# A change to a kernel

A Trainium2 kernel in Tile. Each change is traced through the code before it is run; then its result is given, and at the end why.

## The inputs

From the reference program:

~~~python
D_MODEL = 1024
BATCH = 1
SEQ = 1024
DEPTH = 2
CTX_LEN = 256
GRID_W = 64
NORM_EPS = 1e-6
D_MIX = D_MODEL
RG_WIDTH = D_MIX // 4
SSD_WIDTH = D_MIX // 4
DA_WIDTH = D_MIX - RG_WIDTH - SSD_WIDTH
RG_HEADS = 4
RG_BLOCK = RG_WIDTH // RG_HEADS
RG_CONV = 4
RG_C = 8.0
SSD_HEADDIM = 64
SSD_HEADS = SSD_WIDTH // SSD_HEADDIM
SSD_GROUPS = 2
SSD_STATE = 64
SSD_CONV = 4
SSD_CHUNK = 128
SSD_XBC = SSD_WIDTH + 2 * SSD_GROUPS * SSD_STATE
DA_HEADS = 4
DA_HEAD_DIM = DA_WIDTH // (2 * DA_HEADS)
DA_V_DIM = 2 * DA_HEAD_DIM
ROPE_BASE = 10000.0
Q_BLOCK = 128
D_FF = ((8 * D_MODEL + 3 * 256 - 1) // (3 * 256)) * 256
IN_SIZES = (RG_WIDTH, RG_WIDTH, SSD_WIDTH, SSD_XBC, 2 * SSD_HEADS, DA_WIDTH, DA_WIDTH, DA_HEADS * DA_V_DIM)
D_IN = sum(IN_SIZES)
IN_OFFSETS = tuple(int(v) for v in np.cumsum(IN_SIZES)[:-1])
kernel_name = "hybrid_rglru_ssd_diffattn_dit_block"
F32 = jnp.float32
~~~

The reference program's inputs, by name, type and shape:

~~~text
x: float32 [1, 1024, 1024]
c: float32 [1, 1024]
ctx: float32 [1, 256, 1024]
c_ctx: float32 [1024]
w_mod: float32 [2, 1024, 6144]
b_mod: float32 [2, 6144]
norm1_g: float32 [2, 1024]
w_in: float32 [2, 1024, 2824]
rg_conv_w: float32 [2, 4, 256]
rg_conv_b: float32 [2, 256]
rg_w_a: float32 [2, 2, 4, 64, 64]
rg_b_a: float32 [2, 2, 256]
rg_w_x: float32 [2, 2, 4, 64, 64]
rg_b_x: float32 [2, 2, 256]
rg_lambda: float32 [2, 2, 256]
ssd_conv_w: float32 [2, 4, 512]
ssd_conv_b: float32 [2, 512]
ssd_dt_bias: float32 [2, 2, 4]
ssd_a_log: float32 [2, 2, 4]
ssd_d: float32 [2, 4]
ssd_norm_g: float32 [2, 256]
da_lambda: float32 [2, 4, 64]
da_subln_g: float32 [2, 128]
w_out: float32 [2, 1024, 1024]
norm2_g: float32 [2, 1024]
w_gate: float32 [2, 1024, 2816]
w_up: float32 [2, 1024, 2816]
w_down: float32 [2, 2816, 1024]
final_norm_g: float32 [1024]
~~~

## The kernel

This version passes the check below. Parts that the changes do not touch are left out, as marked.

~~~python
import math
from contextlib import ExitStack
import concourse.bass as bass
import concourse.tile as tile
from concourse import mybir
from concourse._compat import with_exitstack
F32 = mybir.dt.float32
F32R = mybir.dt.float32r
AF = mybir.ActivationFunctionType
ALU = mybir.AluOpType
AX = mybir.AxisListType
P = 128
DM = 1024
KD = 8
NCX = 256
NLAT = 1024
T = NCX + NLAT
DEPTH = 2
DFF = 2816
NF = DFF // P
EPS = 1e-6
RAWB, SPLB, ADAB = 2, 3, 2
TAILQ = 2
BLK = {"c": (0, 256), "a": (256, 512), "b": (768, 512)}
C_RGX, C_RGG, C_Z, C_XBC, C_DT, C_Q, C_K, C_V = 0, 256, 512, 768, 1280, 1288, 1800, 2312
LN_EXP = "natural_log_exp_and_others"
GAP = 3
LAT0 = NCX + GAP
PADW = NCX + GAP + NLAT + GAP
CVW = NCX + GAP + NLAT
SEGS = ((0, 0, 256), (256, LAT0, 512), (768, LAT0 + 512, 512))
R_BMOD, R_N1, R_N2, R_RCW, R_RCB, R_RBA, R_RBX, R_RLAM = 0, 48, 56, 64, 72, 74, 78, 82
R_SCW, R_SCB, R_SNG, R_SUB, NROW = 86, 102, 106, 108, 109
@with_exitstack
def kernel_body(ctx: ExitStack, tc: tile.TileContext, I, out, dbg=None):
    nc = tc.nc
    sy = nc.sync
    dve = nc.vector
    act = nc.scalar
    pool = nc.gpsimd
    pe = nc.tensor
    const = ctx.enter_context(tc.tile_pool(name="const", bufs=1))
    wp = ctx.enter_context(tc.tile_pool(name="wp", bufs=1))
    tmp = ctx.enter_context(tc.tile_pool(name="tmp", bufs=6))
    uid = [0]
    def nm(s):
        uid[0] += 1
        return f"{s}{uid[0]}"
    def open_pool(name, bufs=1, space=None, side=None):
        kw = {} if space is None else {"space": space}
        if side is not None:
            kw["side"] = side
        return tc.alloc_tile_pool(name=nm(name), bufs=bufs, reuse_waits="tile", **kw)
    PS = [None]
    def open_banks(n):
        PS[0] = open_pool("ps", n, bass.MemoryType.PSUM)
    def close_banks():
        PS[0].release()
    def bank(shape):
        return PS[0].tile(shape, F32, tag="b", name=nm("b"))
    def t2k(shape, dt=F32):
        return tmp.tile(shape, dt, tag="t", name=nm("t"))
    def mm3(o, wh, wl, xh, xl, first, last):
        pe.matmul(o, wh, xh, start=first, stop=False)
        pe.matmul(o, wh, xl, start=False, stop=False)
        pe.matmul(o, wl, xh, start=False, stop=last)
    rr = {}
    def turn(key, seq):
        rr[key] = rr.get(key, -1) + 1
        return seq[rr[key] % len(seq)]
    def split(hi, lo, src, lo_eng=None):
        act.copy(hi, src)
        (lo_eng or dve).tensor_tensor(lo, src, hi.bitcast(F32), ALU.subtract)
    def weave(dep, fill):
        need = 0
        for more in dep:
            need += more
            while need > 0:
                got = next(fill, None)
                if got is None:
                    break
                need -= got
    def run(gen):
        for _ in gen:
            pass
    def chain(*gens):
        for g in gens:
            yield from g
    def alternate(*gens):
        gens = list(gens)
        while gens:
            for g in list(gens):
                got = next(g, None)
                if got is None:
                    gens.remove(g)
                else:
                    yield got
    class Weights:
        def __init__(self):
            self.specs, self.raw, self.out = [], {}, {}
            self.i = self.nd = self.ns = 0
        def add(self, parts, shape, eng=None, scale=None):
            self.specs.append((parts, shape, eng, scale))
        def dma(self):
            while self.nd < len(self.specs) and self.nd < self.ns + RAWB:
                parts, shape = self.specs[self.nd][:2]
                t = wp.tile(shape, F32, tag="raw", name=nm("wr"), bufs=RAWB)
                for dst, src in parts:
                    sy.dma_start(t if dst is None else t[dst], src)
                self.raw[self.nd] = t
                self.nd += 1
        def prepare(self, upto):
            while self.ns < min(upto, len(self.specs)):
                self.dma()
                _, shape, eng, scale = self.specs[self.ns]
                t = self.raw.pop(self.ns)
                hi = wp.tile(shape, F32R, tag="hi", name=nm("wh"), bufs=SPLB)
                lo = wp.tile(shape, F32R, tag="lo", name=nm("wl"), bufs=SPLB)
                if scale is None:
                    split(hi, lo, t, turn("w", (dve, dve, pool)) if eng is None else eng)
                else:
                    act.activation(hi, t, AF.Copy, scale=scale)
                    dve.scalar_tensor_tensor(lo, t, scale, hi.bitcast(F32), ALU.mult, ALU.subtract)
                self.out[self.ns] = (hi, lo)
                self.ns += 1
            self.dma()
        def get(self):
            self.prepare(self.i + 1)
            self.i += 1
            return self.out.pop(self.i - 1)
        def ahead(self, n=1):
            self.prepare(self.i + n)
    W = Weights()
    def cols(w, c0, n=P):
        return w[:, c0:c0 + n].rearrange("(k p) f -> p k f", p=P)
    def preload(name):
        return tc.keep_in_program_order(act.preload_act_table_set(name))
    open_banks(7)
    hf = open_pool("hf", side="right")
    h = hf.tile([P, KD, T], F32, name=nm("h"))
    st0 = open_pool("st0", side="right")
    stx = open_pool("stx")
    XT0 = {}
    def load_in(i):
        src = I["ctx"][0, i * P:(i + 1) * P, :] if i < 2 else I["x"][0, (i - 2) * P:(i - 1) * P, :]
        XT0[i] = stx.tile([P, DM], F32, name=nm("xt"))
        sy.dma_start(XT0[i], src)
    def tr_in(i):
        for q in range(2):
            ps = bank([P, 4, P])
            for j in range(4):
                pe.transpose(ps[:, j, :], XT0[i][:, (4 * q + j) * P:(4 * q + j + 1) * P], ident)
            (dve.tensor_copy if q else act.copy)(h[:, 4 * q:4 * q + 4, i * P:(i + 1) * P], ps)
    load_in(0)
    load_in(1)
    cr = const.tile([16, P], F32, name="cr")
    ident = const.tile([P, P], F32, name="ident")
# ... lines 158 to 160 left out
    cm = const.tile([P, 2, P], F32, name="cm")
# ... lines 162 to 164 left out
    M_LE, M_GE = cm[:, 0, :], cm[:, 1, :]
    gtr = const.tile([P, P], F32R, name="gtr")
    ltr = const.tile([P, P], F32R, name="ltr")
    ohr = const.tile([P, 2, P], F32R, name="ohr")
    oh = t2k([P, 2, P])
    ones = const.tile([P, P], F32, name="ones")
    epsc = const.tile([P, 1], F32, name="epsc")
# ... lines 172 to 193 left out
    cst = const.tile([P, KD, 32], F32, name="cst")
# ... lines 195 to 205 left out
    modT = [const.tile([P, 2, 48], F32, name=nm("mod")) for _ in range(DEPTH)]
    A1 = [const.tile([P, 2, 8], F32, name=nm("A1")) for _ in range(DEPTH)]
    A2 = [const.tile([P, 2, 8], F32, name=nm("A2")) for _ in range(DEPTH)]
    ADA = {"dma": 0, "i": 0}
    ADA_STEPS = [(l, g, half, k) for l in range(DEPTH) for g in range(3) for half in range(2) for k in range(KD)]
    def adaln_dma(upto, pl=None):
        while ADA["dma"] < min(upto, len(ADA_STEPS)):
            l, g, half, k = ADA_STEPS[ADA["dma"]]
            t = (pl or wp).tile([P, 4, 256], F32, tag="ada", name=nm("aw"), bufs=12 if pl else ADAB)
            src = I["w_mod"][l][k * P:(k + 1) * P, 2048 * g:2048 * (g + 1)].rearrange("p (j n) -> p j n", j=4)
            sy.dma_start(t, src[:, :, 256 * half:256 * half + 256])
            ADA["w", ADA["dma"]] = t
            ADA["dma"] += 1
    def adaln_step(upto, pl=None):
# ... lines 220 to 226 left out
        if k == 0:
            ADA[0] = PS[0].tile([P, 256], F32, tag="ada", name=nm("ada"), bufs=1)
        ps = ADA[0]
# ... lines 230 to 248 left out
    def sect(l, i, b, d):
        v = 1 if b == "c" else 0
        return modT[l][:, v, 8 * i + d:8 * i + d + 1]
    def dram(shape, name):
        return tc.dram_tile(shape, F32, name=nm(name))
    def norm_add(acc, h, b, d):
        s0, n = BLK[b]
        if d == 0:
            act.activation(acc, h[:, d, s0:s0 + n], AF.Square)
        else:
            sq = t2k([P, n])
            act.activation(sq, h[:, d, s0:s0 + n], AF.Square)
            dve.tensor_tensor(acc, acc, sq, ALU.add)
    def new_acc(b):
        return tmp.tile([P, BLK[b][1]], F32, tag="nacc", name=nm("nacc"), bufs=1)
    def norm(h, b, A, Sh, x, acc=None, pl=None):
        s0, n = BLK[b]
        ps = bank([P, n])
        if pl is None:
            pe.matmul(ps, ones, acc, start=True, stop=True)
            rstd = tmp.tile([P, n], F32, tag="nrs", name=nm("nrs"), bufs=1)
        else:
            for d in range(KD):
                sq = t2k([P, n])
                act.activation(sq, h[:, d, s0:s0 + n], AF.Square)
                pe.matmul(ps, ones, sq, start=(d == 0), stop=(d == KD - 1))
            rstd = pl.tile([P, n], F32, name=nm("nrs")) if b == "b" else tmp.tile([P, n], F32, tag={"c": "nacc", "a": "nrs"}[b], name=nm("nrs"), bufs=1)
            yield 0
        act.activation(rstd, ps, AF.Ln, scale=1.0 / DM, bias=epsc)
        act.activation(rstd, rstd, AF.Exp, scale=-0.5)
        yield 0
        if callable(x):
            x = x()
        for d in range(KD):
            t = t2k([P, n])
            if d % 2:
                dve.scalar_tensor_tensor(t, h[:, d, s0:s0 + n], A(d), rstd, ALU.mult, ALU.mult)
                act.activation(x[0][:, d, :], t, AF.Identity, bias=Sh(d))
                dve.scalar_tensor_tensor(x[1][:, d, :], t, Sh(d), x[0][:, d, :].bitcast(F32), ALU.add, ALU.subtract)
            else:
                pool.tensor_tensor(t, h[:, d, s0:s0 + n], rstd, ALU.mult)
                act.activation(x[0][:, d, :], t, AF.Identity, scale=A(d), bias=Sh(d))
                act.activation(t, t, AF.Identity, scale=A(d), bias=Sh(d))
                dve.tensor_tensor(x[1][:, d, :], t, x[0][:, d, :].bitcast(F32), ALU.subtract)
            yield 1.2
    def norm1(l, h, b, x, acc=None, pl=None):
        v = 1 if b == "c" else 0
        return norm(h, b, lambda d: A1[l][:, v, d:d + 1], lambda d: sect(l, 0, b, d), x, acc, pl)
    def norm2(l, h, b, x, acc=None):
        v = 1 if b == "c" else 0
        return norm(h, b, lambda d: A2[l][:, v, d:d + 1], lambda d: sect(l, 3, b, d), x, acc)
    def new_x(xp, b):
        n = BLK[b][1]
        return (xp.tile([P, KD, n], F32R, tag="xh" + b, name=nm("xh")),
                xp.tile([P, KD, n], F32R, tag="xl" + b, name=nm("xl")))
    def proj(w, X, b):
        n = BLK[b][1]
        ps = bank([P, n])
        for k in range(KD):
            mm3(ps, w[0][:, k, :], w[1][:, k, :], X[b][0][:, k, :], X[b][1][:, k, :], k == 0, k == KD - 1)
        W.ahead()
        return ps
    def ptime(b):
        return BLK[b][1] * 24 * 0.417e-3
    def unit(X, blks, evac, done=None, ada=0):
        w = W.get()
        for b in blks:
            evac(b, proj(w, X, b))
            adaln_step(ada)
            yield ptime(b)
        if done is not None:
            done()
    def silu2(dst, ps):
        t = t2k([P, ps.shape[-1]])
        act.activation(t, ps, AF.Tanh, scale=0.5)
        dve.scalar_tensor_tensor(dst, t, 1.0, ps, ALU.add, ALU.mult)
    for l in range(DEPTH):
        last = l == DEPTH - 1
        w_in = I["w_in"][l]
        def wcol(w, c0, eng=None, scale=None):
            W.add([(None, cols(w, c0))], [P, KD, P], eng, scale)
# ... lines 330 to 342 left out
        for hd in range(4):
            wcol(w_in, C_K + hd * P, dve)
            wcol(w_in, C_Q + hd * P, None, 0.125)
        for b in ("ab" if last else "cab"):
            for d in range(KD):
                wcol(I["w_out"][l], d * P)
        for fp in range(NF // 2):
# ... lines 350 to 352 left out
            for fi in range(2):
                f = 2 * fp + fi
                W.add([(None, I["w_down"][l][f * P:(f + 1) * P, :])], [P, DM])
    hD = dram([P, KD, T], "hD")
    prm_rows = [stx.tile([NROW, P], F32, name=nm("pr")) for _ in range(DEPTH)]
    rows = ((R_BMOD, "b_mod", "(r p) -> r p"), (R_N1, "norm1_g", "(r p) -> r p"), (R_N2, "norm2_g", "(r p) -> r p"),
# ... lines 359 to 363 left out
    def load_row(n):
        for _ in range(n):
            if small:
                l, r0, name, how = small.pop(0)
                src = I[name][l].rearrange(how, p=P)
                sy.dma_start(prm_rows[l][r0:r0 + src.shape[0], :], src)
# ... lines 370 to 377 left out
    def stats(b):
        s0, n = BLK[b]
        for i in range(s0 // P, (s0 + n) // P):
            tr_in(i)
        next(pend[b])
        next(pend[b])
    preload(LN_EXP)
    X = {}
    pend = {b: norm1(0, h, b, lambda b=b: X[b], None, st0) for b in "cab"}
    stats("c")
    for _ in range(4):
        adaln_step(16, stx)
    stats("a")
    for l in range(DEPTH):
        ps = bank([P, P])
        pe.transpose(ps[:, 0:NROW], prm_rows[l], ident[0:NROW, 0:NROW])
        t = const.tile([P, NROW], F32, name=nm("prm"))
# ... lines 395 to 403 left out
    stats("b")
    sy.dma_start(hD, h)
    stx.release()
    xp = open_pool("x")
    for b in "cab":
        X[b] = new_x(xp, b)
    run(pend["c"])
    run(pend["a"])
    for l in range(DEPTH):
        b8 = const.tile([P, 2, 8], F32, name=nm("b8"))
# ... lines 414 to 418 left out
        dk = const.tile([P, 2], F32, name=nm("dk"))
# ... lines 420 to 426 left out
        lw = const.tile([P, 4], F32, name=nm("lw"))
# ... lines 428 to 436 left out
    for l in range(DEPTH):
        t = prmT[l]
        d = {}
        half = const.tile([P, NROW], F32, name=nm("hf"))
        dve.tensor_scalar(half, t, 0.5, None, ALU.mult)
        d["half"] = half
        ca = const.tile([P, 2, 4], F32, name=nm("ca"))
# ... lines 444 to 450 left out
        gs = const.tile([P, 1], F32, name=nm("gs"))
        dve.tensor_scalar(gs, t[:, R_SUB:R_SUB + 1], 1.0 - lam_init, None, ALU.mult)
        d["gs"] = gs
        par.append(d)
    pend = pend["b"]
    for l in range(DEPTH):
        last = l == DEPTH - 1
        pt = prmT[l]
        half = par[l]["half"]
        ca = par[l]["ca"]
        ob = "ab" if last else "cab"
        mixD = [dram([P, T], "mix") for _ in range(8)]
        qD = [dram([P, T], "q") for _ in range(4)]
# ... lines 464 to 470 left out
        for n_, s_ in (("raw", [P, 10, 8]), ("dt", [P, 10, 8]), ("a", [P, 10, 8]), ("ah", [P, 10, 8]), ("al", [P, 10, 8]),
                       ("w", [P, 2, 10, 4]), ("dec", [P, 10, 4])):
            dtp[n_] = dtpool.tile(s_, F32, name=nm("dt" + n_))
        adhr = dtpool.tile([P, 10, 8], F32R, name=nm("adhr"))
        rgp = [open_pool("rg0"), None]
        def rgt(tag, bufs=1, w=CVW):
            return rgp[0 if tag in ("pad", "xc", "G") else 1].tile([P, w], F32, tag=tag, name=nm(tag), bufs=bufs)
        def conv_unit(wcol, bcol, cw, then, tag="cv"):
# ... lines 479 to 482 left out
            def evac(b, ps):
                s0, n = BLK[b]
                o = 2 + (s0 if b == "c" else s0 + GAP)
                act.copy(pad[:, o:o + n], ps)
            def done():
                cv = rgt(tag)
                act.activation(cv, pad[:, 0:CVW], AF.Identity, scale=cw[:, wcol(0):wcol(0) + 1], bias=cw[:, bcol:bcol + 1])
                for j in range(1, 4):
                    dve.scalar_tensor_tensor(cv, pad[:, j:j + CVW], cw[:, wcol(j):wcol(j) + 1], cv, ALU.mult, ALU.add)
                then(cv)
            return unit(X, "cab", evac, done)
        RGS = {}
        def rgx_unit(ch):
            return conv_unit(lambda j: R_RCW + 2 * j + ch, R_RCB + ch, pt, lambda cv: RGS.__setitem__(("x", ch), cv), "xc")
        def rgg_unit(ch):
            G = rgt("G")
            RGS["g", ch] = G
            def evac(b, ps):
                s0, n = BLK[b]
                o = s0 if b == "c" else s0 + GAP
                act.activation(G[:, o:o + n], ps, AF.Gelu_apprx_tanh)
            return unit(X, ob, evac)
        def xbc_unit(c4):
            def then(cv):
                t = rgt("ct")
                act.activation(t, cv, AF.Tanh)
                dve.scalar_tensor_tensor(t, t, 1.0, cv, ALU.add, ALU.mult)
                sy.dma_start(xbcD[:, c4, 0:NCX], t[:, 0:NCX])
                sy.dma_start(xbcD[:, c4, NCX:T], t[:, LAT0:CVW])
            return conv_unit(lambda j: R_SCW + 4 * j + c4, R_SCB + c4, half, then)
        def z_unit(c2):
            def evac(b, ps):
                s0, n = BLK[b]
                zt = t2k([P, n])
                silu2(zt, ps)
                sy.dma_start(zD[:, c2, s0:s0 + n], zt)
            return unit(X, ob, evac)
        def rglru(ch):
            xc = RGS["x", ch]
            G = RGS["g", ch]
            bd = {}
            for d in range(2):
                for wi, wn in enumerate(("rg_w_a", "rg_w_x")):
                    t = rgt(f"bd{d}{wi}", 1, P)
                    pool.memset(t, 0.0)
                    for hh in range(2):
                        sy.dma_start(t[64 * hh:64 * hh + 64, 64 * hh:64 * hh + 64], I[wn][l, d, 2 * ch + hh])
                    bd[d, wi] = t
            H = []
            yield 4
            for d in range(2):
                R, IX, A, Q = rgt("R"), rgt("I"), rgt("A"), rgt("Q")
                pool.memset(R[:, NCX:LAT0], 0.0)
                pool.memset(IX[:, NCX:LAT0], 0.0)
                for wi, dst, rb in ((0, R, R_RBA), (1, IX, R_RBX)):
                    for _, o, n in SEGS:
                        ps = bank([P, n])
                        pe.matmul(ps, bd[d, wi], xc[:, o:o + n], start=True, stop=True)
                        act.activation(dst[:, o:o + n], ps, AF.Tanh, scale=0.5, bias=half[:, rb + 2 * d + ch:rb + 2 * d + ch + 1])
                cc = 2 * d + ch
                yield 2.5
                act.activation(A, R, AF.Exp, scale=ca[:, 0, cc:cc + 1], bias=ca[:, 0, cc:cc + 1])
                act.activation(R, R, AF.Tanh, scale=ca[:, 1, cc:cc + 1], bias=ca[:, 1, cc:cc + 1])
                pool.tensor_tensor(Q, A, A, ALU.mult)
                yield 2.5
                dve.scalar_tensor_tensor(IX, IX, 1.0, xc, ALU.add, ALU.mult)
                yield 2.5
                dve.scalar_tensor_tensor(Q, Q, 1.0, R, ALU.add, ALU.mult)
                act.activation(Q, Q, AF.Sqrt)
                yield 2.5
                dve.scalar_tensor_tensor(IX, Q, 0.5, IX, ALU.mult, ALU.mult)
                hd = rgt("H") if d == 0 else R
                rev = (lambda a: a) if d == 0 else (lambda a: a[:, ::-1])
                dve.tensor_tensor_scan(rev(hd[:, 0:NCX]), rev(A[:, 0:NCX]), rev(IX[:, 0:NCX]), 0.0, ALU.mult, ALU.add)
                he = hd[:, NCX - 1:NCX] if d == 0 else hd[:, 0:1]
                yield 2.5
                dve.tensor_tensor_scan(rev(hd[:, LAT0:CVW]), rev(A[:, LAT0:CVW]), rev(IX[:, LAT0:CVW]), he, ALU.mult, ALU.add)
                H.append(hd)
                yield 2.5
            for s0, o, n in ((0, 0, NCX), (NCX, LAT0, NLAT)):
                if last and s0 == 0:
                    continue
                pool.tensor_tensor(H[0][:, o:o + n], H[0][:, o:o + n], H[1][:, o:o + n], ALU.add)
                pool.tensor_tensor(H[0][:, o:o + n], H[0][:, o:o + n], G[:, o:o + n], ALU.mult)
                sy.dma_start(mixD[ch][:, s0:s0 + n], H[0][:, o:o + n])
        def v_half(hv):
            w4 = [W.get(), W.get()]
            n = 256 if hv else 264
            for j in range(10):
                b = "c" if j < 2 else ("a" if j < 6 else "b")
                o = j * P - BLK[b][0]
                ps = bank([P, n])
                for k in range(KD):
                    mm3(ps, X[b][0][:, k, o:o + P], X[b][1][:, k, o:o + P],
                        w4[k // 4][0][:, k % 4, :], w4[k // 4][1][:, k % 4, :], k == 0, k == KD - 1)
                W.ahead()
                vt = t2k([P, 256])
                act.copy(vt, ps[:, 0:256])
                if hv == 0:
                    dve.tensor_copy(dtp["raw"][:, j, :], ps[:, 256:264])
                else:
                    adaln_step(ada0)
                sy.dma_start(vD[j * P:(j + 1) * P, 256 * hv:256 * hv + 256], vt)
                yield 2.65
        u = alternate(rgx_unit(0), rgg_unit(0))
        weave(pend, g_lim(u, 4))
        run(u)
        if l == 0:
            st0.release()
        hf.release()
        rgp[1] = open_pool("rg1")
        def lazy(*fs):
            for f in fs:
                yield from f()
        weave(rglru(0), f1 := lazy(*[(lambda c=c: xbc_unit(c)) for c in (2, 3, 0, 1)]))
        run(f1)
        run(rgx_unit(1))
        run(rgg_unit(1))
        weave(rglru(1), f2 := lazy(lambda: v_half(0), lambda: z_unit(0), lambda: z_unit(1)))
        run(f2)
        dtraw, dtv, adt, adh, adl, wdt, dec = (dtp[k] for k in ("raw", "dt", "a", "ah", "al", "w", "dec"))
        def ssd(sp):
            def st(shape, tag, bufs=1, dt=F32, p=sp):
                return p.tile(shape, dt, tag=tag, name=nm(tag), bufs=bufs)
            dve.tensor_tensor(dtraw, dtraw, bc8[l][:, 0:1, :].to_broadcast([P, 10, 8]), ALU.add)
            softplus(dtv.rearrange("p j c -> p (j c)"), dtraw.rearrange("p j c -> p (j c)"), [P, 80])
            dve.tensor_tensor(adt, dtv, bc8[l][:, 1:2, :].to_broadcast([P, 10, 8]), ALU.mult)
            act.copy(adhr, adt)
            act.copy(adh, adhr.bitcast(F32))
            dve.tensor_tensor(adl, adt, adh, ALU.subtract)
            yield 5
            pw = bank([P, 2, 10, 4])
            pe.matmul(pw[:, 0], gtr.bitcast(F32), adt[:, :, 0:4], start=True, stop=True)
            pe.matmul(pw[:, 1], ltr.bitcast(F32), adt[:, :, 4:8], start=True, stop=True)
            act.activation(wdt, pw, AF.Exp)
            for d in range(2):
                dve.tensor_tensor(wdt[:, d], wdt[:, d], dtv[:, :, 4 * d:4 * d + 4], ALU.mult)
            pd = bank([P, 10, 4])
            pe.matmul(pd, ohr.bitcast(F32)[:, 0, :], adt[:, :, 0:4], start=True, stop=False)
            pe.matmul(pd, ohr.bitcast(F32)[:, 1, :], adt[:, :, 4:8], start=False, stop=True)
            act.activation(dec, pd, AF.Exp)
            Hent = st([P, 10, 256], "He")
            pool.memset(Hent[0:64, 0, :], 0.0)
            pool.memset(Hent[64:128, 1, :], 0.0)
            XIN, XT, BWS, OTH = {}, {}, {}, {}
            def load_x(j):
                XIN[j] = st([P, 4, P], "xin", 4)
                sy.dma_start(XIN[j], xbcD[:, :, j * P:(j + 1) * P])
            def x_tok(j, n):
                ps = bank([P, n, P])
                for i in range(n):
                    pe.transpose(ps[:, i, :], XIN[j][:, i, :], ident)
                XT[j] = st([P, n, P], "xt", 3)
                act.copy(XT[j], ps)
            pa = open_pool("ssda")
            Sall = pa.tile([P, 10, 256], F32, name=nm("Sall"))
            load_x(0)
            load_x(1)
            for it in range(12):
                if it < 10:
                    if it + 2 < 10:
                        load_x(it + 2)
                    x_tok(it, 3)
                if 0 <= it - 2 < 10:
                    j = it - 2
                    ps = bank([P, 4, 64])
                    for hh in range(4):
                        pe.matmul(ps[:, hh, :], BWS[j][:, hh, :, :].rearrange("p d n -> p (d n)"),
                                  XT[j][:, hh // 2, 64 * (hh % 2):64 * (hh % 2) + 64], start=True, stop=True)
                    act.copy(Sall[:, j, :].rearrange("p (h q) -> p h q", h=4), ps)
                if 0 <= it - 1 < 10:
                    j = it - 1
                    BW = st([P, 4, 2, 64], "BW", 2, p=pa)
                    BWS[j] = BW
                    bv = XT[j][:, 2, :].rearrange("p (g n) -> p g n", g=2)
                    for d in range(2):
                        for g in range(2):
                            pool.tensor_tensor(BW[:, 2 * g:2 * g + 2, d, :],
                                               bv[:, g:g + 1, :].to_broadcast([P, 2, 64]),
                                               wdt[:, d, j, 2 * g:2 * g + 2][:, :, None].to_broadcast([P, 2, 64]), ALU.mult)
                yield 2.2
            orders = (list(range(10)), [1, 0] + list(range(9, 1, -1)))
            for s in range(9):
# ... lines 666 to 672 left out
                if s % 3 == 2:
                    yield 2.6
            pa.release()
            pb = open_pool("ssdb")
            cbd = []
            for i in range(2):
                t = pb.tile([P, 2, P], F32, name=nm("cbd"))
                pool.memset(t, 0.0)
                cbd.append(t)
            js = list(range(2 if last else 0, 10))
            nj = len(js)
            def b0(j):
                load_x(j)
                t0 = j * P
                Cd = st([P, 2, P], "Cd", 3, p=pb)
                csrc = xbcD[:, 3, t0:t0 + P].rearrange("(g n) t -> n g t", n=64)
                sy.dma_start(Cd[0:64], csrc)
                sy.dma_start(Cd[64:128], csrc)
                cb = cbd[j % 2]
                sy.dma_start(cb[0:64, 0, :], xbcD[0:64, 3, t0:t0 + P])
                sy.dma_start(cb[64:128, 1, :], xbcD[64:128, 3, t0:t0 + P])
                OTH["Cd", j] = Cd
            def b1(j):
                x_tok(j, 2)
                gp = bank([P, 2, P])
                pe.matmul(gp, XIN[j][:, 2, :], cbd[j % 2], start=True, stop=True)
                OTH["gp", j] = gp
                for d in range(2):
                    mk = (M_LE, M_GE)[d][:, None, :].to_broadcast([P, 4, P])
                    for n_, sc in (("amh", adh), ("aml", adl)):
                        t = st([P, 4, P], f"{n_}{d}", 1, F32R, p=pb)
                        pool.tensor_tensor(t, mk, sc[:, j, 4 * d:4 * d + 4][:, :, None].to_broadcast([P, 4, P]), ALU.mult)
                        OTH[n_, d, j] = t
            def b2(j):
                E = []
# ... lines 708 to 720 left out
                CE = st([P, 4, P], "CE", 1, p=pb)
# ... lines 722 to 733 left out
                    dve.tensor_tensor(E[0][:, 2 * g:2 * g + 2, :], E[0][:, 2 * g:2 * g + 2, :], gp[:, g:g + 1, :].to_broadcast([P, 2, P]), ALU.mult)
                OTH["M", j], OTH["CE", j] = E[0], CE
            def b3(j):
                t0 = j * P
                zt = st([P, 2, P], "z", 2, p=pb)
                sy.dma_start(zt, zD[:, :, t0:t0 + P])
                y = st([P, 2, P], "y", 2, p=pb)
                yp = bank([P, 2, 2, P])
                for g in range(2):
                    pe.matmul(yp[:, g], XT[j][:, g, :], OTH["M", j][:, 2 * g:2 * g + 2, :], start=True, stop=False)
                    pe.matmul(yp[:, g], Hent[:, j, P * g:P * g + P], OTH["CE", j][:, 2 * g:2 * g + 2, :], start=False, stop=True)
                for g in range(2):
                    for hh in range(2):
                        r = slice(64 * hh, 64 * hh + 64)
                        dve.scalar_tensor_tensor(y[r, g, :], XIN[j][r, g, :], dsk[l][r, g:g + 1], yp[r, g, hh, :], ALU.mult, ALU.add)
                dve.scalar_tensor_tensor(y, y, 0.5, zt, ALU.mult, ALU.mult)
                sq = st([P, 2, P], "sq", 1, p=pb)
                act.activation(sq, y, AF.Square)
                OTH["y", j], OTH["sq", j] = y, sq
            def b4(j):
                y = OTH["y", j]
                np_ = bank([P, 2, P])
                pe.matmul(np_, ones, OTH["sq", j], start=True, stop=True)
                rs = st([P, 2, P], "rs", 1, p=pb)
                act.activation(rs, np_, AF.Ln, scale=1.0 / P, bias=epsc)
                act.activation(rs, rs, AF.Exp, scale=-0.5)
                for g in range(2):
                    dve.scalar_tensor_tensor(y[:, g, :], y[:, g, :], pt[:, R_SNG + g:R_SNG + g + 1], rs[:, g, :], ALU.mult, ALU.mult)
                    sy.dma_start(mixD[2 + g][:, j * P:(j + 1) * P], y[:, g, :])
            b0(js[0])
            for it in range(nj + 3):
                if it + 1 < nj:
                    b0(js[it + 1])
                if 0 <= it - 3 < nj:
                    b4(js[it - 3])
                if 0 <= it - 2 < nj:
                    b3(js[it - 2])
                yield 2.6
                if 0 <= it - 1 < nj:
                    b2(js[it - 1])
                if it < nj:
                    b1(js[it])
                yield 2.6
            pb.release()
        def qk_unit(hd, isq):
            dst = (qD if isq else kD)[hd]
            def evac(b, ps):
                s0, n = BLK[b]
                y = t2k([P, n])
                if b == "c":
                    act.copy(y, ps)
                else:
                    o = s0 - NCX
                    rt = t2k([P, n])
                    dve.stream_shuffle(rt, ps, [i ^ 16 for i in range(32)])
                    dve.tensor_tensor(y, ps, cosT[:, o:o + n], ALU.mult)
                    pool.tensor_tensor(rt, rt, sinT[:, o:o + n], ALU.mult)
                    dve.tensor_tensor(y, y, rt, ALU.add)
                sy.dma_start(dst[:, s0:s0 + n], y)
            yield from unit(X, "ab" if (isq and last) else "cab", evac, None, ada0)
        rgp[1].release()
        rgp[0].release()
        rope = open_pool("rope")
        cosT = rope.tile([P, NLAT], F32, name=nm("cos"))
        sinT = rope.tile([P, NLAT], F32, name=nm("sin"))
        sy.dma_start(cosT, I["k_rope"][:, 0, :])
        sy.dma_start(sinT, I["k_rope"][:, 1, :])
        sp = open_pool("ssd")
        preload(LN_EXP)
        qk_units = [(lambda a=a, q=q: qk_unit(a, q)) for a in range(4) for q in (False, True)]
        f3 = lazy(lambda: v_half(1), *qk_units[:-TAILQ])
        weave(ssd(sp), f3)
        run(f3)
        sp.release()
        at0 = open_pool("att0", side="right")
        AT = {}
        def att(shape, tag, bufs=1, dt=F32, pl=None):
            return (pl or AT[1]).tile(shape, dt, tag=tag, name=nm(tag), bufs=bufs)
        AT[0] = at0
        HD = {}
        def prep(hd):
            q0 = NCX if last else 0
            eng = dve if hd == 0 else pool
            pl = AT[hd % 2]
            D = HD[hd] = {}
            def load(c, isq):
                t0 = q0 if isq else 0
                raw = D[c, isq] = att([P, T], "raw", 2, F32, at0)
                src = (qD if isq else kD)[hd][64 * c:64 * c + 64, t0:T]
                sy.dma_start(raw[0:64, t0:T], src)
                sy.dma_start(raw[64:128, t0:T], src)
            def first():
                for n in ("kh", "kl", "qs"):
                    D[n] = att([P, 2, T], n, 1, F32R, pl)
                load(0, False)
                load(1, False)
            def split_k(c):
                split(D["kh"][:, c, :], D["kl"][:, c, :], D[c, False], eng)
                load(c, True)
            def split_q(c):
                raw, qs = D[c, True][:, q0:T], D["qs"][:, c, q0:T]
                act.copy(qs, raw)
                eng.tensor_tensor(qs[64:128], raw[64:128], qs[64:128].bitcast(F32), ALU.subtract)
            def load_v():
                D["vt"] = att([P, 10, P], "v", 1, F32, pl)
                sy.dma_start(D["vt"], vD[:, hd * P:(hd + 1) * P].rearrange("(j p) d -> p j d", p=P))
            return [first, lambda: split_k(0), lambda: split_k(1), lambda: split_q(0), lambda: split_q(1), load_v]
        units = []
        for hd in range(4):
            units += [(hd, qb, qt) for qb in range(1, 5) for qt in range(2)]
            if not last:
                units.append((hd, 0, 1))
        per = len(units) // 4
        U = {}
        def nkey(qb):
            return NCX if qb == 0 else T
        def qk(i, c):
            hd, qb, qt = units[i]
            D = HD[hd]
            nk = nkey(qb)
            if c == 0:
                U[i] = dict(m=att([P, 4], "m", 3), l=att([P, 4], "l", 3), p=[])
            u = U[i]
            if qb == 0:
                if c == 1:
                    return
                parts = [(t, cc, t * P) for t in range(2) for cc in range(2)]
            else:
                parts = [(qt, c, qb * 256 + qt * P)]
            n = len(parts)
            s = sps.tile([P, n, nk], F32, tag="s", name=nm("s"))
            for a, (_, cc, tq) in enumerate(parts):
                for k0 in range(0, nk, 512):
                    w = min(512, nk - k0)
                    pe.matmul(s[:, a, k0:k0 + w], D["qs"][:, cc, tq:tq + P], D["kh"][:, cc, k0:k0 + w], start=True, stop=False)
                    pe.matmul(s[:, a, k0:k0 + w], D["qs"][:, cc, tq:tq + P], D["kl"][:, cc, k0:k0 + w], start=False, stop=True)
            dve.tensor_reduce(u["m"][:, c:c + n], s, AX.X, ALU.max, negate=True)
            pt_ = {cc: att([P, n // 2 * nk if n > 1 else nk], *(("p1", 3) if cc else ("p0", 4))) for cc in {cc for _, cc, _ in parts}}
            for a, (_, cc, _) in enumerate(parts):
                p = pt_[cc][:, a // 2 * nk:(a // 2 + 1) * nk]
                act.activation(p, s[:, a, :], AF.Exp, bias=u["m"][:, c + a:c + a + 1], accum_out=u["l"][:, c + a:c + a + 1])
                u["p"].append(p)
        def weigh(i):
            u = U[i]
            n = len(u["p"])
            dve.reciprocal(u["l"][:, 0:n], u["l"][:, 0:n])
            for a in range(1, n, 2):
                p = u["p"][a]
                pool.tensor_scalar(p, p, u["l"][:, a:a + 1], nlam[l], ALU.mult, ALU.mult)
        def combine(i):
            u = U[i]
            for a in range(0, len(u["p"]), 2):
                p0, p1 = u["p"][a:a + 2]
                dve.scalar_tensor_tensor(p0, p0, u["l"][:, a:a + 1], p1, ALU.mult, ALU.add)
# ... lines 888 to 901 left out
        def pv(i, part):
            hd, qb, _ = units[i]
            nch = nkey(qb) // P
            if part == 0:
                HD["o", hd, qb] = bank([P, 256])
            op = HD["o", hd, qb]
            for j in range(nch // 2 * part, nch // 2 * (part + 1)):
                pe.matmul(op, HD[hd]["vt"][:, j, :], HD["w", hd, qb][:, j, :], start=(j == 0), stop=(j == nch - 1))
            if part == 1:
                o = att([P, 256], "o", 3)
                dve.tensor_copy(o, op)
                HD["o", hd, qb] = o
# ... lines 914 to 920 left out
                return
            if part == 1:
                sp_ = bank([P, 256])
                pe.matmul(sp_, ones, HD["s", hd, qb], start=True, stop=True)
                rs = att([P, 256], "rs", 2)
                act.activation(rs, sp_, AF.Ln, scale=1.0 / P, bias=epsc)
                act.activation(rs, rs, AF.Exp, scale=-0.5)
                HD["r", hd, qb] = rs
                return
            rs = HD["r", hd, qb]
            dve.scalar_tensor_tensor(o, o, par[l]["gs"], rs, ALU.mult, ALU.mult)
            sy.dma_start(mixD[4 + hd][:, qb * 256:(qb + 1) * 256], o)
        todo = prep(0)
        todo.pop(0)()
        for _ in lazy(*qk_units[-TAILQ:]):
            if todo:
                todo.pop(0)()
        for f in todo:
            f()
        rope.release()
        dtpool.release()
        xp.release()
        close_banks()
        AT[1] = open_pool("att1")
        sps = open_pool("sps", 2, bass.MemoryType.PSUM)
        open_banks(2)
        preload(LN_EXP)
        todo = []
        nu = len(units)
        def isu(i):
            return 0 <= i < nu
        def second(i):
            return isu(i) and units[i][2] == 1
        for s in range(nu + 7):
            if s < nu and s % per == 0 and units[s][0] < 3:
                todo = prep(units[s][0] + 1)
            if isu(s - 3):
                trans(s - 3, 0)
            if isu(s - 1):
                weigh(s - 1)
            if second(s - 5):
                subln(s - 5, 0)
            if isu(s):
                qk(s, 0)
            if isu(s - 2):
                combine(s - 2)
            if isu(s - 3):
                trans(s - 3, 1)
            if second(s - 4):
                pv(s - 4, 0)
            if isu(s):
                qk(s, 1)
            if isu(s - 3):
                trans(s - 3, 2)
            if second(s - 4):
                pv(s - 4, 1)
            if second(s - 5):
                subln(s - 5, 1)
            if second(s - 6):
                subln(s - 6, 2)
            if todo:
                todo.pop(0)()
        AT[1].release()
        at0.release()
        close_banks()
        sps.release()
        open_banks(7)
        xp = open_pool("x")
        hf = open_pool("hf", side="right")
        h = hf.tile([P, KD, T], F32, name=nm("h"))
        ACC = {}
        def load_mix(b):
            s0, n = BLK[b]
            sy.dma_start(h[:, :, s0:s0 + n], hD[:, :, s0:s0 + n])
            mx = new_x(xp, b)
            for k in range(KD):
                mr = t2k([P, n])
                sy.dma_start(mr, mixD[k][:, s0:s0 + n])
                split(mx[0][:, k, :], mx[1][:, k, :], mr, (dve, pool)[k % 2])
            return {b: mx}
        def outproj(b, mx):
            s0, n = BLK[b]
            ACC[b] = None
            acc = None
            for d in range(KD):
                w = W.get()
                ps = proj(w, mx, b)
                yield ptime(b)
                dve.scalar_tensor_tensor(h[:, d, s0:s0 + n], ps, sect(l, 2, b, d), h[:, d, s0:s0 + n], ALU.mult, ALU.add)
                if acc is None:
                    acc = ACC[b] = new_acc(b)
                norm_add(acc, h, b, d)
        X2 = {}
        pend = None
        for b in ob:
            mx = load_mix(b)
            g = outproj(b, mx)
            if pend is not None:
                next(g)
                weave(pend, g)
            run(g)
            X2[b] = new_x(xp, b)
            pend = norm2(l, h, b, X2[b], ACC[b])
        hid = {}
        hp = open_pool("hid", side="right")
        def gate_up(fi, blks):
            wg, wu = W.get(), W.get()
            for b in blks:
                s0, n = BLK[b]
                g = proj(wg, X2, b)
                u = proj(wu, X2, b)
                s = t2k([P, n])
                silu2(s, g)
                dve.scalar_tensor_tensor(s, s, 0.5, u, ALU.mult, ALU.mult)
                hh = hp.tile([P, n], F32R, tag=f"hh{fi}{b}", name=nm("hh"))
                hl = hp.tile([P, n], F32R, tag=f"hl{fi}{b}", name=nm("hl"))
                split(hh, hl, s)
                hid[fi, b] = (hh, hl)
                if not last:
                    adaln_step(96)
                yield 2 * ptime(b)
        def down(b, wd, acc=False):
            s0, n = BLK[b]
            for d in range(KD):
                ps = bank([P, n])
                if d == 2:
                    W.ahead()
                for fi in range(2):
                    mm3(ps, wd[fi][0][:, d * P:(d + 1) * P], wd[fi][1][:, d * P:(d + 1) * P],
                        hid[fi, b][0], hid[fi, b][1], fi == 0, fi == 1)
                yield ptime(b) / 4
                dve.scalar_tensor_tensor(h[:, d, s0:s0 + n], ps, sect(l, 5, b, d), h[:, d, s0:s0 + n], ALU.mult, ALU.add)
                if acc:
                    if d == 0:
                        ACC[b] = new_acc(b)
                    norm_add(ACC[b], h, b, d)
        for fp in range(NF // 2):
            end = fp == NF // 2 - 1
            for fi in range(2):
                g = gate_up(fi, ob)
                if pend is not None:
                    early = [next(g) for _ in range(len(ob) - 1)] if False else None
                    weave(pend, g_lim(g, len(ob) - 1))
                    pend = None
                run(g)
            wd = [W.get(), W.get()]
            if not end:
                for b in ob:
                    run(down(b, wd))
            elif not last:
                X = {}
                for b in ob:
                    g = down(b, wd, True)
                    if pend is not None:
                        weave(pend, g)
                    run(g)
                    X[b] = new_x(xp, b)
                    if b == "c":
                        preload(LN_EXP)
                    pend = norm1(1, h, b, X[b], ACC[b])
            else:
                for b in ob:
                    run(down(b, wd))
        hp.release()
        if not last:
            hD = dram([P, KD, T], "hD")
            sy.dma_start(hD, h)
    gr = wp.tile([P, DM], F32, tag="raw", name=nm("gr"), bufs=RAWB)
    sy.dma_start(gr, I["final_norm_g"].partition_broadcast(P))
    for j in range(2, 10):
        ps2 = []
        ss = t2k([P, 4])
# ... lines 1093 to 1102 left out
        o = wp.tile([P, DM], F32, tag="hi" if j % 2 else "lo", name=nm("fo"), bufs=SPLB)
# ... lines 1104 to 1107 left out
    hf.release()
    xp.release()
    close_banks()
    in_order(tc, ("Pool",))
def in_order(tc, engines):
    info = mybir.DependencyInfo(mybir.DependencyClass.NoSync, mybir.DependencyReason.DATA)
    prev = {}
    for i in list(tc.nc.cur_bb.bb.instructions):
        e = str(i.engine).split(".")[-1]
        if e not in engines or "Tile" in type(i).__name__:
            continue
        if e in prev:
            tc.add_manual_dep(i, prev[e], info, reason="program order")
        prev[e] = i.name
def g_lim(g, n):
    for _ in range(n):
        got = next(g, None)
        if got is None:
            return
        yield got
_INS = ['x', 'c', 'ctx', 'c_ctx', 'w_mod', 'b_mod', 'norm1_g', 'w_in', 'rg_conv_w', 'rg_conv_b', 'rg_w_a', 'rg_b_a',
        'rg_w_x', 'rg_b_x', 'rg_lambda', 'ssd_conv_w', 'ssd_conv_b', 'ssd_dt_bias', 'ssd_a_log', 'ssd_d',
# ... lines 1130 to 1147 left out
def kernel(**inputs):
# ... lines 1149 to 1157 left out
    for name, a in given.items():
        arrays[f"in_{name}_dram"] = a
        aps[name] = nc.dram_tensor(f"in_{name}_dram", a.shape, _mybir.dt.from_np(a.dtype), kind="ExternalInput").ap()
    out = nc.dram_tensor("out_0_dram", (1, NLAT, DM), F32, kind="ExternalOutput").ap()
# ... lines 1162 to 1166 left out
~~~

## The check

Each version is built for the chip and then run in the instruction-level simulator with its race detector on. The run must end, and the outputs must be finite and agree with the reference within bounds. A version can fail by a data race, a semaphore race, a deadlock, NaN or inf, wrong values, a read of memory that it has not written, or a refusal by the build. The simulator fills memory that was never written with NaN and refuses most reads of bytes that still belong to an earlier tile. Tile gives a tile its slot at its first write; tiles of one tag take their slots in the order in which the code first writes them, while other ready work may be reordered; a deadlock over slots is found when the kernel is built.

## Change 1, to the kernel above

~~~diff
--- before.py
+++ after.py
@@ -21,6 +21,7 @@
 EPS = 1e-6
 RAWB, SPLB, ADAB = 2, 3, 2
 TAILQ = 2
+SHARE = (0.9, 0.9)
 BLK = {"c": (0, 256), "a": (256, 512), "b": (768, 512)}
 C_RGX, C_RGG, C_Z, C_XBC, C_DT, C_Q, C_K, C_V = 0, 256, 512, 768, 1280, 1288, 1800, 2312
 LN_EXP = "natural_log_exp_and_others"
@@ -71,10 +72,10 @@
     def split(hi, lo, src, lo_eng=None):
         act.copy(hi, src)
         (lo_eng or dve).tensor_tensor(lo, src, hi.bitcast(F32), ALU.subtract)
-    def weave(dep, fill):
+    def weave(dep, fill, share=1.0):
         need = 0
         for more in dep:
-            need += more
+            need += more * share
             while need > 0:
                 got = next(fill, None)
                 if got is None:
@@ -585,7 +586,8 @@
                 sy.dma_start(vD[j * P:(j + 1) * P, 256 * hv:256 * hv + 256], vt)
                 yield 2.65
         u = alternate(rgx_unit(0), rgg_unit(0))
-        weave(pend, g_lim(u, 4))
+        run(g_lim(u, 2))
+        weave(pend, g_lim(u, 2))
         run(u)
         if l == 0:
             st0.release()
@@ -802,7 +804,7 @@
         preload(LN_EXP)
         qk_units = [(lambda a=a, q=q: qk_unit(a, q)) for a in range(4) for q in (False, True)]
         f3 = lazy(lambda: v_half(1), *qk_units[:-TAILQ])
-        weave(ssd(sp), f3)
+        weave(ssd(sp), f3, SHARE[l])
         run(f3)
         sp.release()
         at0 = open_pool("att0", side="right")
@@ -989,22 +991,24 @@
         hf = open_pool("hf", side="right")
         h = hf.tile([P, KD, T], F32, name=nm("h"))
         ACC = {}
+        MX = {}
         def load_mix(b):
             s0, n = BLK[b]
-            sy.dma_start(h[:, :, s0:s0 + n], hD[:, :, s0:s0 + n])
-            mx = new_x(xp, b)
+            mx = MX[b] = new_x(xp, b)
             for k in range(KD):
                 mr = t2k([P, n])
                 sy.dma_start(mr, mixD[k][:, s0:s0 + n])
                 split(mx[0][:, k, :], mx[1][:, k, :], mr, (dve, pool)[k % 2])
-            return {b: mx}
-        def outproj(b, mx):
+                if k == 0:
+                    sy.dma_start(h[:, :, s0:s0 + n], hD[:, :, s0:s0 + n])
+                yield 0
+        def outproj(b):
             s0, n = BLK[b]
             ACC[b] = None
             acc = None
             for d in range(KD):
                 w = W.get()
-                ps = proj(w, mx, b)
+                ps = proj(w, MX, b)
                 yield ptime(b)
                 dve.scalar_tensor_tensor(h[:, d, s0:s0 + n], ps, sect(l, 2, b, d), h[:, d, s0:s0 + n], ALU.mult, ALU.add)
                 if acc is None:
@@ -1012,13 +1016,16 @@
                 norm_add(acc, h, b, d)
         X2 = {}
         pend = None
-        for b in ob:
-            mx = load_mix(b)
-            g = outproj(b, mx)
+        run(load_mix(ob[0]))
+        for i, b in enumerate(ob):
+            side = [load_mix(ob[i + 1])] if i + 1 < len(ob) else []
             if pend is not None:
-                next(g)
-                weave(pend, g)
-            run(g)
+                side.insert(0, pend)
+            for _ in outproj(b):
+                for g in side:
+                    next(g, None)
+            for g in side:
+                run(g)
             X2[b] = new_x(xp, b)
             pend = norm2(l, h, b, X2[b], ACC[b])
         hid = {}
~~~

### Trace

**Step 1, the diff by hunk.**
- Hunk 1 adds `SHARE = (0.9, 0.9)`, a Python constant.
- Hunk 2: `weave` takes `share=1.0` and scales `need`.
- Hunk 3: `run(g_lim(u, 2))` then `weave(pend, g_lim(u, 2))` in place of `weave(pend, g_lim(u, 4))`. It moves the first projections against the pending norm of block b. It touches X["b"] (tags `xhb`, `xlb`), banks of tag "b", and `t`.
- Hunk 4: the SSD weave uses `SHARE[l]`. It alters the interleaving of `ssd(sp)` with `f3`.
- Hunk 5: `load_mix` becomes a generator, fills `MX[b]`, and moves the `h` load behind k == 0.
- Hunk 6: the outproj loop steps `pend` and the next block's `load_mix` between projections.

**Step 2, hunks 1 and 2.** `SHARE` has two entries and `l` runs over `range(DEPTH)`, which is 0 and 1, so the index is in range. With the default `share`, `need += more * share` is the old sum. The other weave calls pull exactly as before.

**Step 3, hunk 3 at layer 0.** `u = alternate(rgx_unit(0), rgg_unit(0))`. `unit` does one block per `next`: `for b in blks: evac(b, proj(w, X, b))`, then `yield ptime(b)`. `rgx_unit` ends in `unit(X, "cab", evac, done)`; part of `conv_unit` is left out, but that return line is printed. `rgg_unit` uses `unit(X, ob, evac)`.

At l = 0, `ob` is "cab", so u gives rgx c, rgg c, rgx a, rgg a, rgx b, rgg b. X["c"] and X["a"] were finished by `run(pend["c"])` and `run(pend["a"])`. The first two pulls read c. The two pulls under the weave read a. None touches X["b"] before `pend` ends, and `run(u)` then takes the b blocks. Layer 0 is in order.

**Step 4, hunk 3 at layer 1.** Here `last` is true and `ob = "ab" if last else "cab"` gives "ab". `alternate` takes one step of each generator in turn:
- pull 1: rgx c
- pull 2: rgg a
- pull 3: rgx a
- pull 4: rgg b
- pull 5: rgx b

Pull 4 is block b, not a. Question: does it come before `pend` has written X["b"]?

`pend` at this point is the last one set at the end of layer 0, `pend = norm1(1, h, b, X[b], ACC[b])` with b = "b", since that layer's `ob` is "cab". It has `pl` None, so it yields 0 after rstd, and then writes x[0][:, d, :] and x[1][:, d, :] and yields 1.2 for each d from 0 to 7.

`ptime("a")` is 512 * 24 * 0.417e-3 = 5.12. Now the weave with `g_lim(u, 2)`, after pulls 1 and 2 have run outside it:
- yield 0: need 0, nothing pulled.
- d = 0: need 1.2, pull 3 (rgx a), need -3.92.
- d = 1: -2.72.
- d = 2: -1.52.
- d = 3: -0.32.
- d = 4: 0.88, positive, so pull 4 (rgg b) is taken.

At pull 4 only d = 0..4 of X["b"] have been written. `proj` then runs `for k in range(KD)` over `X[b][0][:, k, :]` and `X[b][1][:, k, :]` for k = 0..7. The matmuls for k = 5, 6 and 7 are traced before `pend` writes those slices.

**Step 5, could the old call have done the same?** In the old form all four pulls lay inside the weave. With the layer 1 lengths:
- d = 0: 1.2, pull rgx c (2.56), need -1.36.
- d = 1: -0.16.
- d = 2: 1.04, pull rgg a, need -4.08.
- d = 3: -2.88.
- d = 4: -1.68.
- d = 5: -0.48.
- d = 6: 0.72, pull rgx a, need -4.40.
- d = 7: -3.20.

Three pulls were made, and pull 4 fell to `run(u)` after `pend` had ended. That resolves the passing code: the fourth step was reserved but never reached. The new early pulls spend the two cheap steps outside the weave and so bring the fourth one inside.

**Step 6, what the early reads meet.** Could a dependency save them? Dependencies are tracked from the access history in trace order. The read of slices 5..7 comes before their write, so it is ordered ahead of that write as a read-then-write pair; it cannot wait for a write not yet traced.

The tile X["b"] of layer 1 comes from `new_x(xp, b)` with tag `xhb`. It takes its slot at its first write, d = 0 of `pend`. The same pool and tags earlier held MX["b"] and X2["b"] of layer 0, and no `bufs` is given, so with `open_pool("x")` at bufs=1 there is one slot. Slices 5..7 therefore still carry the bytes of X2["b"], never written under the new tile. The simulator refuses most reads of bytes that belong to an earlier tile, likely this plain matmul's too. The first such read is the k = 5 matmul of rgg b in layer 1. If it did go ahead, G of block b would be wrong, but the refusal comes earlier.

**Step 7, hunk 4.** `ssd` and `f3` have separate outputs (mixD[2], mixD[3] against vD, qD, kD). `v_half(1)` skips the `dtp["raw"]` write, as hv is 1. A share of 0.9 only pulls fewer fills per yield; `run(f3)` takes the rest before `sp.release()`. The bank `gp` is held from b1 to b2 across no more fills than before. `softplus` is partly left out; the call site is unchanged.

**Step 8, hunks 5 and 6.**
- Writers of MX: `run(load_mix(ob[0]))` completes block one, and each later `load_mix` is drained by `for g in side: run(g)` before its `outproj` starts. Hence `proj(w, MX, b)` finds all eight slices, and the h load precedes the h update.
- The accumulator: `nacc` has bufs=1. After outproj's first yield, `pend`'s first `next` traces the matmul on the old `acc` and both rstd activations. `new_acc(b)` follows, so its slot is freed by an earlier matmul.
- `norm2` has nine yields against outproj's eight; the remainder runs in the drain, before the next `pend` takes `nrs`.
- X2["a"] is allocated after `outproj("a")` has traced all its reads of MX["a"]; tags differ by block, so the prefetched mx does not share a slot with another block.
- The `t` tiles of `mr` are each read by an act copy and a subtract traced right behind, so none is held across a yield. The moved h load writes only block b's columns, while the side norm reads the previous block's.

**Step 9, weighing.** The hunks around outproj and SSD hold together. Layer 1's rgg b projection reads X["b"] slices 5..7 before `norm1` has written them, on every schedule, because it follows from trace order and fixed counts. The expected first failure is a refused read of another tile's bytes in layer 1.

Verdict before the run: it reads memory that it has not written, or goes out of bounds (chance of passing: 3 in 100).

### Result

The version read memory that it had not written, or went out of bounds.

~~~text
RuntimeError: Attempt to read data for sbuf tensor xh2453_14479 (id: 1550) accessed memory that's potentially conflicting with
  - xh1469_7537 (line 303, id: 978)
~~~

## Trying a fix

Step 4 finds this fault, and step 6 the refused read. The message names only tiles: xh2453_14479 (id 1550) is likely layer 1's X["b"], and xh1469_7537 (id 978) layer 0's X2["b"] in the same slot. The limit of 2 must be 1 when `last` is true.

~~~diff
--- before.py
+++ after.py
@@ -588,5 +588,5 @@
         u = alternate(rgx_unit(0), rgg_unit(0))
         run(g_lim(u, 2))
-        weave(pend, g_lim(u, 2))
+        weave(pend, g_lim(u, 1 if last else 2))
         run(u)
         if l == 0:
~~~

In layer 1 the weave can take only rgx a; `pend` then writes all eight slices before `run(u)` takes rgg b and rgx b. Layer 0 keeps two early c pulls and two woven a pulls. Weight order and tile counts stay the same. The remaining risk is a later fault in layer 1's SSD weave or output projection, hidden until now; their drains and single `nacc` slot appear ordered. Chance of passing: 90 in 100.

The patched version passed the check.

The pass confirms that holding rgg b back until `pend` ends removes the refused read; the patched version was not run on a chip. The patch cures the fault and keeps the change, giving up only the fourth pull under layer 1's norm. "The limit of 2 must be 1" is too strong: running one step ahead instead of two would also keep pull 4 out. No run tested the SSD and output-projection hunks alone.

## Why change 1 failed

The deciding rule is how Tile tracks dependencies, in the order in which the code is traced: a matmul traced before the writes of its slices is ordered ahead of them and cannot wait for them. The check then refuses this read of bytes that still belong to an earlier tile.

Before the change the weave was allowed four pulls. In layer 1 it ended after three, so the fourth fell to `run(u)`.

A chip would go wrong too: the program multiplies stale layer 0 values for slices 5 to 7, giving wrong gates (not run).

The trace in hindsight. The forecast was right, and by the true cause. Step 4 decided it, and its count holds; step 6 gave the tag and slot, which the two tiles of the message fit. A statement in step 5 is false: "spend the two cheap steps outside the weave". In layer 1 the first two are rgx c at 2.56 and rgg a at 5.12, so only one is cheap; the count does not depend on it. Two remarks in step 7 are wrong or unproven. "Across no more fills than before" need not hold for every chunk, since a smaller share also shifts where the fills fall and a single chunk can gain one. And `softplus` is not "partly left out": no line of its definition is printed. The result settles that the build did not refuse the early read. The failing run does not test steps 7 and 8 in full, since it stops in layer 1; the patched version keeps those hunks and passed with them. The finding did not rest on left-out lines.

To carry over. When a change moves a fixed number of generator steps ahead of the producer they were woven with, list the steps for each layer, since a shorter block list shifts which block a step reads, and recount how far the producer has got at each pull.
